# A change to a kernel

A Trainium2 kernel in Tile for eight cores. Each change is traced through the code before it is run; then its result is given, and at the end why.

## The inputs

From the reference program:

~~~python
D_MODEL = 1024
BATCH = 1
SEQ = 512
DEPTH = 1
N_META = 16
FOURIER_GROUPS = 4
FOURIER_GROUP_DIM = 128
FOURIER_WIDTH = FOURIER_GROUPS * FOURIER_GROUP_DIM
CONV_HEADS = 8
CONV_HEAD_DIM = 64
CONV_WIDTH = CONV_HEADS * CONV_HEAD_DIM
CONV_TAPS = 3
N_BRANCHES = 2
D_FF = 2816
RMS_EPS = 1e-6
IN_COLS = FOURIER_WIDTH + 3 * CONV_WIDTH + N_BRANCHES * D_MODEL
DILATED_PATTERNS = ((128, 1), (512, 4), (2048, 16))
N_GROUPS = len(DILATED_PATTERNS)
HEADS_PER_GROUP = 4
N_HEADS_A = N_GROUPS * HEADS_PER_GROUP
HEAD_DIM = 128
QKV_WIDTH = N_HEADS_A * HEAD_DIM
ATTN_OUT = HEADS_PER_GROUP * HEAD_DIM
CONV_DIM = D_MODEL
CONV_WIDTH_2 = 31
FFN_CONV_WIDTH = 3
N_BUCKETS = 32
MAX_DISTANCE = 2048
IN_WIDTH = 3 * QKV_WIDTH + 2 * CONV_DIM + 2 * D_MODEL
LN_EPS = 1e-5
NEG_INF = -1e30
_drawn_inputs = setup_float32
def setup_float32(seed=0):
    out = dict(first_inputs(seed))
    for name, value in second_inputs(seed + 1).items():
        if name != "x":
            out[name + "_2"] = value
    return out
def setup_float32(seed=0):
    import zlib
    import numpy as np
    out = dict(_drawn_inputs(seed))
    spreads = {}
    factors = {'b_gates': 8.0,
     'conv_b_mix': 7.19,
     'g_mix_post': 3.018,
     'g_ffn_pre': 2.872,
     'conv_b_ffn': 5.981,
     'g_ffn_post': 14.79,
     'b_gate_2': 38.48,
     'conv_ln_b_2': 55.926,
     'ffn_conv_b_2': 23.197,
     'rel_bias_2': 3.258,
     'conv_dw_b_2': 31.187,
     'conv_ln_g_2': 23.206,
     'norm_mix_pre_2': 4.672,
     'norm_mix_post_2': 17.342,
     'norm_ffn_pre_2': 4.257,
     'norm_ffn_post_2': 19.8}
    for name, (base, spread) in spreads.items():
        noise = np.random.default_rng([zlib.crc32(name.encode()), seed]).standard_normal(out[name].shape)
        drawn = base * np.exp(spread * noise) if base else spread * noise
        out[name] = __import__('jax').numpy.asarray(drawn.astype(out[name].dtype))
    for name, factor in factors.items():
        out[name] = (out[name] * factor).astype(out[name].dtype)
    return out
def setup_inputs():
    return {k: jnp.asarray(v).astype(jnp.bfloat16) for k, v in setup_float32(0).items()}
~~~

## The kernel

This version passes the check below. Parts that the changes do not touch are left out, as marked.

~~~python
import numpy as np
import ml_dtypes
import concourse.bass as bass
from concourse import mybir
from concourse.libnrt import ArmIdentity
from concourse.replica_groups import get_dma_mask_from_physical, get_hbm_peer
BF = mybir.dt.bfloat16
F32 = mybir.dt.float32
HF = mybir.dt.float16
I32 = mybir.dt.int32
ALU = mybir.AluOpType
ACTF = mybir.ActivationFunctionType
AX = mybir.AxisListType
ET = mybir.EngineType
D = 1024
L1 = 528
NEG = -1e30
GROUP = [list(range(8))]
def input_shard_spec():
    return {
        "w_down": (None, ("core_a", "core_b", "hbm"), None),
        "w_down_2": (None, ("core_a", "core_b", "hbm"), None),
    }
def _bf(a):
    return np.ascontiguousarray(np.asarray(a, np.float32)).astype(ml_dtypes.bfloat16)
def _dft_tables():
    c = np.arange(128)
    ang = 2 * np.pi * ((c[:, None] * c[None, :]) % 128) / 128
    feat = np.concatenate([np.cos(ang), np.sin(ang)], 1) / np.sqrt(128.0)
    t = np.arange(L1)
    seq = np.zeros((2, L1, 2, 264))
    for hf in range(2):
        tp = (15 + 64 * np.arange(8)[:, None] + 33 * hf + np.arange(33)[None, :]).reshape(-1)
        a = 2 * np.pi * ((t[:, None] * tp[None, :]) % L1) / L1
        seq[hf, :, 0] = np.cos(a) / np.sqrt(L1)
        seq[hf, :, 1] = -np.sin(a) / np.sqrt(L1)
    return feat.astype(np.float16), seq.reshape(2 * L1, 528).astype(np.float16)
def _bucket(dist):
    d = np.maximum(dist, 1).astype(np.float32)
    large = 16 + (np.log(d / np.float32(16)) / np.float32(np.log(2048 / 16)) * np.float32(16)).astype(np.int32)
    large = np.minimum(large, 31)
    return np.where(dist < 16, dist, large)
def _bias_tables():
    dist = 543 - np.arange(800)
    valid = dist >= 0
    b = _bucket(np.maximum(dist, 0))
    onehot = np.zeros((32, 800))
    onehot[b[valid], np.arange(800)[valid]] = 1.0
    mask = np.full((3, 800), NEG)
    mask[0][valid & (dist <= 128)] = 0.0
    mask[1][valid & (dist % 4 == 0)] = 0.0
    mask[2][valid & (dist % 16 == 0)] = 0.0
    return _bf(onehot), _bf(mask)
def kernel(tc, ins, outs):
    nc = tc.nc
    out = outs[0]
    pid = nc.partition_id()
    hf = pid % 2
    g4 = pid // 2
    feat_np, seq_np = _dft_tables()
    onehot_np, mask_np = _bias_tables()
# ... lines 62 to 66 left out
    bvec_d = nc.dram_tensor("bvec_scratch", [3, 768], BF)
    sb = tc.sbuf_pool(name="sb", bufs=1)
    psp = tc.psum_pool(name="ps", bufs=8)
    with sb as P, psp as PS, tc.manual_schedule(engines={ET.Activation, ET.Pool, ET.SP}):
        def T(shape, dt, name, tag=None):
            return P.tile(shape, dt, name=name, tag=tag or name)
        def bank(dt=F32):
            return PS.tile([128, 512 if dt == F32 else 1024], dt, name="bank", tag="bank")
        mm = nc.tensor.matmul
        V = nc.vector
        A = nc.scalar
        G = nc.gpsimd
        def bc(ap, shape):
            return ap.to_broadcast(shape)
        NP, ND = 11, 14
        def after(dma, gate):
            tc.add_manual_dep(
                dma.ins, gate.ins.name,
                mybir.DependencyInfo(mybir.DependencyClass.Sync, mybir.DependencyReason.DATA),
                reason="keep prefetch behind the exchange",
            )
        tick = T([128, 8], F32, "tick")
        nticks = [0]
        def mark():
            i = nticks[0]
            nticks[0] += 1
            return G.memset(tick[:, i:i + 1], 0.0)
        def win(base, steps):
            return bass.AP(base.tensor, base.offset, [list(base.ap[0])] + [list(q) for q in steps])
        def r8(name):
            return ins[name][0].rearrange("(k p) -> k p", p=128)
        LNEXP = "natural_log_exp_and_others"
        A.preload_act_table_set(LNEXP)
# ... lines 100 to 113 left out
        identf = T([128, 128], F32, "identf")
        def warm(src, n, cols):
            ps = bank()
            for _ in range(n):
                mm(ps[:, :cols], onesh[:], src, start=True, stop=True)
        xt = T([128, 5, D], BF, "xt", "xt")
        x2 = ins["x"][0]
        vg = T([8, 128], BF, "vg")
        nc.scalar.dma_start(out=idf[:], in_=ident_d[:, :])
        nc.sync.dma_start(out=xt[:, 0, :], in_=x2[0:128, :])
        nc.scalar.dma_start(out=xt[0:16, 4, :], in_=ins["meta_tokens"][:, :])
        for i in range(1, 4):
            nc.sync.dma_start(out=xt[:, i, :], in_=x2[128 * i:128 * i + 128, :])
        G.dma_start(out=vg[:], in_=r8("g_mix_pre"))
        warm(win(onesh[:], [(0, 4), (1, 128)]), 8, 512)
        def wcols(t, src, off, n):
            return nc.sync.dma_start(
                out=t, in_=src[:, bass.ds(off, n)].rearrange("(k p) n -> p k n", p=128)
            )
        w1 = ins["w_in"][0]
        w1s = {}
        w1t = T([128, 8, 768], BF, "w1t", "w1t")
# ... lines 136 to 141 left out
        v0 = T([6, 128], BF, "v0")
        G.dma_start(out=v0[0:2, :], in_=ins["b_gates"][0, bass.ds(pid * 256, 256)].rearrange("(a p) -> a p", p=128))
        G.dma_start(out=v0[2:5, :], in_=ins["conv_w_mix"][0][:, bass.ds(g4 * 128, 128)])
        G.dma_start(out=v0[5:6, :], in_=ins["conv_b_mix"][:, bass.ds(g4 * 128, 128)])
        G.dma_start(out=feat[:], in_=feat_d[:, :])
        wcols(w1s["v"], w1, g4 * 128 + 1536, 128)
        wcols(w1s["b"], w1, g4 * 128 + 1024, 128)
        nc.sync.dma_start(
            out=seq[:, 0:4], in_=seq_d[bass.ds(hf * L1, 512), :].rearrange("(i p) (a t) -> p i a t", p=128, a=2)
        )
        nc.sync.dma_start(
            out=seq[0:16, 4], in_=seq_d[bass.ds(hf * L1 + 512, 16), :].rearrange("p (a t) -> p a t", a=2)
        )
        wcols(w1t[:, :, 512:768], w1, pid * 256 + 2048, 256)
        def wfull(src, kt, name, tag, parts=2):
            t = T([128, kt, D], BF, name, tag)
            w = D // parts
            for q in range(parts):
                d = nc.sync.dma_start(out=t[:, :, w * q:w * q + w], in_=src[:, w * q:w * q + w].rearrange("(k p) n -> p k n", p=128))
                if q == 0:
                    first = d
            return t, first
        def wup_load(src, name):
            t = T([128, 8, 2, 352], BF, name, "wup")
            first = None
            for a in range(2):
                d = nc.sync.dma_start(
                    out=t[:, :, a, :],
                    in_=src[:, bass.ds(pid * 352 + 2816 * a, 352)].rearrange("(k p) n -> p k n", p=128),
                )
                first = first or d
            return t, first
        def wdown_load(src, name):
            t = T([128, 3, D], BF, name, "wdown")
            d = nc.sync.dma_start(out=t[:, 0:2, :], in_=src[0:256, :].rearrange("(k p) n -> p k n", p=128))
            nc.sync.dma_start(out=t[0:96, 2, :], in_=src[256:352, :])
            return t, d
        wc, _ = wfull(ins["w_conv_out"][0], 4, "wc", "w4b")
        xo = T([66, D], BF, "xo")
        V.memset(xo[64:66, :], 0.0)
        nc.sync.dma_start(out=xo[0:1, :], in_=ins["meta_tokens"][15:16, :])
        nc.sync.dma_start(out=xo[1:65, :], in_=x2[bass.ds(pid * 64, 64), :])
        wf, _ = wfull(ins["w_fourier"][0], 4, "wf", "w4a")
        relb = T([32, 12], BF, "relb")
        nc.sync.dma_start(out=relb[:], in_=ins["rel_bias_2"][:, :])
        onehot = T([32, 768], BF, "onehot")
        nc.sync.dma_start(out=onehot[:], in_=onehot_d[:, bass.ds(32 - hf * 32, 768)])
        bmask = T([3, 768], BF, "bmask", "qT")
        nc.sync.dma_start(out=bmask[:], in_=bmask_d[:, bass.ds(32 - hf * 32, 768)])
        gnames = ["g_mix_post", "g_ffn_pre", "g_ffn_post", "norm_mix_pre_2", "norm_mix_post_2", "norm_ffn_pre_2",
                  "norm_ffn_post_2", "conv_ln_g_2", "conv_ln_b_2"]
        v1a = T([24, 128], BF, "v1a")
        v1b = T([82, 128], BF, "v1b")
        for i in range(3):
            G.dma_start(out=v1a[8 * i:8 * i + 8, :], in_=r8(gnames[i]))
        def convvec(wn, bn, name, eng):
            v = T([8, 352], BF, name)
            w = ins[wn][0][:, bass.ds(pid * 352, 3168)]
            for a in range(2):
                eng.dma_start(out=v[3 * a:3 * a + 3, :], in_=w[:, 2816 * a:2816 * a + 352])
            b = ins[bn][0, bass.ds(pid * 352, 3168)]
            eng.dma_start(out=v[6:8, :], in_=bass.AP(b.tensor, b.offset, [[2816, 2], [1, 352]]))
            return v
        v2a = convvec("conv_w_ffn", "conv_b_ffn", "v2a", G)
        wo1 = T([128, 8, D], BF, "wo1", "w8")
        def wo1_piece(q):
            sl = slice(256 * q, 256 * q + 256)
            return nc.sync.dma_start(out=wo1[:, :, sl], in_=ins["w_out"][0][:, sl].rearrange("(k p) n -> p k n", p=128))
        wo1_piece(0)
        wo1_piece(1)
        for i in range(3, 9):
            nc.sync.dma_start(out=v1b[8 * i - 24:8 * i - 16, :], in_=r8(gnames[i]))
        nc.sync.dma_start(out=v1b[48:79, :], in_=ins["conv_dw_w_2"][0][:, bass.ds(pid * 128, 128)])
        nc.sync.dma_start(out=v1b[79:80, :], in_=ins["conv_dw_b_2"][:, bass.ds(pid * 128, 128)])
        nc.sync.dma_start(out=v1b[80:82, :], in_=ins["b_gate_2"][0, bass.ds(pid * 256, 256)].rearrange("(a p) -> a p", p=128))
        class Exchange:
            def __init__(self, dsts, mode):
                self.dsts, self.n = dsts, 0
                self.mode = [mode] * len(dsts) if isinstance(mode, str) else mode
                self.incs = {}
            def __enter__(self):
                self.cm = tc.collective(replica_groups=GROUP, shared_outs=list(self.dsts), sems=len(self.dsts))
                self.cc = self.cm.__enter__()
                return self
            def __exit__(self, *e):
                return self.cm.__exit__(*e)
            def send(self, i, src):
                kw = {"rearrange": "R p S f -> S p R f"} if self.mode[i] == "a2a" else {"repeat": "R p f -> S p R f"}
                self.incs[i] = self.cc.remote_dma_broadcast_einops(self.dsts[i], src, remote_sem=self.cc.sems[i], **kw)
            def send_pair(self, i, src, slot):
                for arm in tc.SwitchCoreId([ET.Pool], n=128):
                    peer = get_hbm_peer(arm.pa)
                    dst = slot(arm.logical % 2)
                    own = get_dma_mask_from_physical(arm.pa.phys, arm.pa.phys)
                    for to, rid, mask in ((peer.peer_pid, peer.peer_routing_id, peer.peer_dma_mask), (arm.pa.pnc, arm.pa.rid, own)):
                        self.cc.remote_dma(dst, src, remote_sem=self.cc.sems[i], pid=to, routing_id=rid, dma_engine_mask=mask)
                    self.incs[i] = peer.peer_dma_mask.bit_count() + own.bit_count()
            def send_root(self, parts):
                place = {a.logical: a.pa for a in (ArmIdentity(k, n=128) for k in range(128))}
                for arm in tc.SwitchCoreId([ET.Pool], n=128):
                    rank = arm.logical % 8
                    base = arm.logical - rank
                    route = [get_dma_mask_from_physical(place[base + r].phys, place[base].phys) for r in range(8)]
                    to = place[base]
                    for i, src, slot in parts:
                        self.cc.remote_dma(slot(rank), src, remote_sem=self.cc.sems[i], pid=to.pnc, routing_id=to.rid,
                                           dma_engine_mask=route[rank])
                    if rank == 0:
                        for i, _, _ in parts:
                            self.cc.wait_inc(self.cc.sems[i], sum(m.bit_count() for m in route), acquire=[self.dsts[i]])
            def wait(self, i):
                self.cc.wait_inc(self.cc.sems[i], self.incs[i], acquire=[self.dsts[i]])
        def transpose_vec(src, rows, cols, name):
            ps = bank(BF)
            nc.tensor.transpose(ps[:cols, :rows], src, ident[:rows, :rows])
            t = T([128, rows], F32, name)
            V.tensor_copy(t[:cols, :], ps[:cols, :rows])
            return t
# ... lines 260 to 267 left out
        def squares(tiles):
            for i in tiles:
                n = 128 if i < 4 else 16
                A.activation(junk[:n, :], xt[:n, i, :], ACTF.Square, accum_out=ss[:n, i:i + 1])
# ... lines 272 to 280 left out
        for dt in range(8):
            if dt in (2, 5, 7):
                A.activation(hT[:, dt, 0:528], pst8[dt][:, 0:528], ACTF.Copy, scale=cg0[:, dt:dt + 1])
            else:
                V.tensor_scalar(hT[:, dt, 0:528], pst8[dt][:, 0:528], cg0[:, dt:dt + 1], None, ALU.mult)
        for k in range(8):
            V.tensor_copy(hTw[:, k], win(hT[:, k, bass.ds(hf * 33 + 14, 483)], [(64, 8), (1, 35)]))
        squares((3,))
        lns = T([128, 5], F32, "lns")
# ... lines 290 to 292 left out
        for i in range(5):
            n = 128 if i < 4 else 16
            V.tensor_scalar(dg[:n, i, :n], ident[:n, :n], rst0[:n, i:i + 1], None, ALU.mult)
        uT = T([128, L1], HF, "uT", "ubuf0")
        psu = []
# ... lines 298 to 302 left out
        def cvb(nm, a, n):
            ps = bank()
            w = n * 8
            for k in range(8):
                mm(ps[:, :w], w1s[nm][:, k, :], hTw[:, k, :, a:a + n], start=k == 0, stop=k == 7)
            return ps[:, :w].rearrange("p (s f) -> p s f", s=8)
# ... lines 309 to 321 left out
        rsw = T([128, 8, 35], F32, "rsw", "tD")
        V.tensor_copy(rsw[:], win(rsb[:, bass.ds(hf * 33 + 14, 483)], [(64, 8), (1, 35)]))
        rsw2 = T([128, 8, 35], F32, "rsw2", "tA")
        G.tensor_tensor(rsw2[:], rsw[:], rsw[:], ALU.mult)
# ... lines 326 to 352 left out
        def gv(name):
            i = gnames.index(name)
            return c1a[:, 8 * i:8 * i + 8] if i < 3 else c1b[0][:, 8 * i - 24:8 * i - 16]
        e1 = T([128, 8, 165], HF, "e1")
        e1f = T([128, 8, 33], HF, "e1f")
        with Exchange([e1[:], e1f[:]], "a2a") as ex:
# ... lines 359 to 364 left out
                    gt = T([128, 4, 66], F32, "gt%d%d" % (gi, h), ("tB", "resB")[h])
                    V.tensor_tensor(gt[:], ps[:, :264].rearrange("p (s f) -> p s f", s=4),
                                    win(rsb[:, 15 + 256 * h:15 + 256 * h + 258], [(64, 4), (1, 66)]), ALU.mult)
                    A.activation(s1[:, 4 * h:4 * h + 4, 33 + 66 * gi:99 + 66 * gi], gt[:], ACTF.Sigmoid, bias=c0[:, gi:gi + 1])
            A.preload_act_table_set(LNEXP)
            ex.send(0, s1[:])
            res = T([128, 8, 66], F32, "res", "resA")
            for q in range(2):
                ps = bank(BF)
                for d4 in range(4):
                    dt = 4 * q + d4
                    nc.tensor.transpose(ps[:, 66 * d4:66 * d4 + 66], xo[:, 128 * dt:128 * dt + 128], ident[:66, :66])
                V.tensor_copy(res[:, 4 * q:4 * q + 4, :], ps[:, :264].rearrange("p (a b) -> p a b", a=4))
            psy = bank()
            for i in range(5):
                n = 128 if i < 4 else 16
                for a in range(2):
                    mm(psy[:, :264], pq[:n, i, 128 * a:128 * a + 128], seq[:n, i, a, :], start=(i == 0 and a == 0), stop=(i == 4 and a == 1))
            V.tensor_copy(s1f[:], psy[:, :264].rearrange("p (s f) -> p s f", s=8))
            ex.send(1, s1f[:])
            mk = mark()
            ex.wait(0)
            ex.wait(1)
        for q in (2, 3):
            dma = wo1_piece(q)
            if q == 2:
                after(dma, mk)
        wup1, _ = wup_load(ins["w_up"][0], "wup1")
        v2b = convvec("ffn_conv_w_2", "ffn_conv_b_2", "v2b", nc.sync)
        def stat(sq, n, eps, name, dt=HF):
            ps = bank()
            for k in range(8):
                mm(ps[:, :n], onesh[:], sq[:, k, :], start=k == 0, stop=k == 7)
            st = T([128, n], F32, name + "s", "std%d" % n)
            A.activation(st[:], ps[:, :n], ACTF.Ln, bias=eps[:], scale=1.0 / D)
            rs = T([128, n], dt, name + "r", "rstd%d%s" % (n, "" if dt == HF else "f"))
            A.activation(rs[:], st[:], ACTF.Exp, scale=-0.5)
            return rs
        def half_copy(r, n, name):
            t = T([128, 8, n], HF, name, "r16")
            A.activation(t[:], r, ACTF.Copy)
            return t
        def blocks(n):
            return ((0, 17), (17, 16), (33, 17), (50, 16)) if n == 66 else ((0, 16), (16, 16), (32, 16), (48, 16))
        def eblock(e, n, b):
            o, w = blocks(n)[b]
            return e[:, 64 * o:64 * (o + w)].rearrange("p (r k f) -> p r k f", r=8, k=8)
        def norm_boundary(groups, n, gpost, gpre, res_in, res16, ex, dst, name):
            with tc.manual_schedule(engines={ET.DVE}):
                sq = T([128, 8, n], BF, name + "sq", "sq")
                t1 = T([128, 8, n], HF, name + "t1", "tC")
                for d0, dn, y in groups:
                    sl = slice(d0, d0 + dn)
                    A.activation(sq[:, sl, :], y, ACTF.Square)
                    V.tensor_tensor(t1[:, sl, :], y, bc(gpost[:, sl].unsqueeze(2), [128, dn, n]), ALU.mult)
                rs = stat(sq, n, eps6, name)
                warm(sq[:].rearrange("p a b -> p (a b)")[:, :512], 4, 512)
                sq2 = T([128, 8, n], BF, name + "sq2", "sq2")
                r16 = T([128, 8, n], HF, name + "r16", "t2h")
                hg = T([128, 8, n], HF, name + "hg", "tD")
                hs = (slice(0, 4), slice(4, 8))
                for sl in hs:
                    V.tensor_tensor(t1[:, sl], t1[:, sl], bc(rs[:].unsqueeze(1), [128, 4, n]), ALU.mult)
                for sl in hs:
                    V.tensor_tensor(r16[:, sl], t1[:, sl], res16[:, sl], ALU.add)
                    if sl.start == 0:
                        A.activation(sq2[:, sl], r16[:, sl], ACTF.Square)
                    else:
                        V.tensor_tensor(sq2[:, sl], r16[:, sl], r16[:, sl], ALU.mult)
                    G.tensor_tensor(hg[:, sl], r16[:, sl], bc(gpre[:, sl].unsqueeze(2), [128, 4, n]), ALU.mult)
                rs2 = stat(sq2, n, eps6, name + "b")
                warm(sq2[:].rearrange("p a b -> p (a b)")[:, :512], 4, 512)
                for b, (o, w) in enumerate(blocks(n)):
                    d = dst[:, 8 * o:8 * (o + w)]
                    V.tensor_tensor(d.rearrange("p (k f) -> p k f", k=8), hg[:, :, o:o + w], bc(rs2[:, o:o + w].unsqueeze(1), [128, 8, w]), ALU.mult)
                    ex.send(b, d)
                    warm(d, 5, 8 * w)
                new = T([128, 8, n], F32, name + "res", {"n1": "resB", "n3": "resA", "n5": "resB"}[name])
                V.tensor_tensor(new[:], t1[:], res_in, ALU.add)
                return new
        def tok_mm(w, kts, rhs, n, split=False, grouped=False, at=None):
            banks = [bank(), bank()]
            if split:
                for ps in banks:
                    mm(ps[:, :4 * n], zeros[:], onesh[:, 0:1].to_broadcast([128, 4 * n]), start=True, stop=False)
            for ks in (range(0, 4), range(4, 8)) if split else (range(kts),):
                for dt in range(8):
                    if at and at[0] == dt:
                        at[1]()
                    c = n * (dt % 4)
                    for k in ks:
                        mm(banks[dt // 4][:, c:c + n], w[:, k, 128 * dt:128 * dt + 128], rhs(k), start=not split and k == 0,
                           stop=k == kts - 1 and (not split or dt % 4 == 3))
            halves = [ps[:, :4 * n].rearrange("p (a b) -> p a b", a=4) for ps in banks]
            return halves if not grouped else [(0, 4, halves[0]), (4, 4, halves[1])]
        def gather_pieces(t):
            n = t.shape[-1] // 64
            return [t[:, 64 * o:64 * (o + w)].rearrange("p (r f) -> p r f", r=8) for o, w in blocks(n)]
        res16 = half_copy(res[:], 66, "res16")
        yb = tok_mm(wc, 4, lambda k: e1[:, 2 * k:2 * k + 2, 0:33], 66)
        ya = tok_mm(wf, 4, lambda k: e1f[:, 2 * k:2 * k + 2, :], 66)
        mg1 = T([128, 8, 66], HF, "mg1", "mg")
        ma = T([128, 8, 66], HF, "ma1", "tA")
        mb = T([128, 8, 66], HF, "mb1", "tB")
        def gview(e, lo, n, branch, h):
            return e[:, 4 * branch + 2 * h:4 * branch + 2 * h + 2, lo:lo + 2 * n].rearrange("p r (a f) -> p r a f", a=2)
        def pairs(ap):
            return ap.rearrange("p (r a) f -> p r a f", a=2)
# ... lines 473 to 475 left out
        for h in range(2):
            sl = slice(4 * h, 4 * h + 4)
            V.tensor_tensor(pairs(ma[:, sl, :]), gview(e1, 33, 66, 0, h), pairs(ya[h]), ALU.mult)
            V.tensor_tensor(mg1[:, sl, :], ma[:, sl, :], mb[:, sl, :], ALU.add)
        mx = tok_mm(wo1, 8, lambda k: mg1[:, k, :], 66, grouped=True)
        h2 = T([128, 8 * 66], HF, "h2", "hs")
        e2 = T([128, 64 * 66], HF, "e2", "big_e")
        with Exchange(gather_pieces(e2), "ag") as ex:
            r1 = norm_boundary(mx, 66, gv("g_mix_post"), gv("g_ffn_pre"), res[:], res16, ex, h2, "n1")
            mk = mark()
            A.preload_act_table_set("gelu_apprx_tanh_and_others")
            for b in range(4):
                ex.wait(b)
        msz = (128, 128, 96)
        def ffn_vecs(v, name):
            c = T([128, 3, 8], F32, name)
            for i, n in enumerate(msz):
                ps = bank(BF)
                nc.tensor.transpose(ps[:n, :8], v[:, 128 * i:128 * i + n], ident[:8, :8])
                V.tensor_copy(c[:n, i, :], ps[:n, :8])
            dgf = T([96, 6, 96], HF, name + "dg")
            for j in range(6):
                V.tensor_scalar(dgf[:, j, :], ident[:96, :96], c[:96, 2, j:j + 1], None, ALU.mult)
            return c, dgf
        tapw = lambda k: c1b[0][:, 48 + k:49 + k]
        diag = T([128, NP, 128], BF, "diag", "w1t")
        bv = T([3, 768], BF, "bv")
        vecs = {}
        def block1_tables():
            vecs["a"] = ffn_vecs(v2a, "c2a")
            c1b.append(transpose_vec(v1b[:], 82, 128, "c1b"))
            V.tensor_scalar(c1b[0][:, 32:48], c1b[0][:, 32:48], 0.25, None, ALU.mult)
            V.tensor_scalar(c1b[0][:, 48:79], c1b[0][:, 48:79], 0.5, None, ALU.mult)
            V.tensor_scalar(c1b[0][:, 80:82], c1b[0][:, 80:82], 0.5, None, ALU.mult)
            for h in range(2):
                ps = bank()
                rel3 = win(relb[:, bass.ds(g4, 9)], [(4, 3)])
                mm(ps[:3, :384], rel3, onehot[:, 384 * h:384 * h + 384], start=True, stop=True)
                V.tensor_tensor(bv[:, 384 * h:384 * h + 384], ps[:3, :384], bmask[:, 384 * h:384 * h + 384], ALU.add)
        wdn1, dma = wdown_load(ins["w_down"][0], "wdn1")
        after(dma, mk)
        w2 = ins["w_in_2"][0]
        w2k = T([128, 8, 3, 128], BF, "w2k")
        w2v = T([128, 8, 3, 128], BF, "w2v")
        w2r = {nm: T([128, 8, 128], BF, "w2" + nm) for nm in ("cv", "cg")}
        w2g = T([128, 8, 256], BF, "w2g")
        w2q = T([128, 8, 3, 128], BF, "w2q", "w4b")
        for nm, off in (("cg", 5632), ("cv", 4608)):
            wcols(w2r[nm][:], w2, pid * 128 + off, 128)
        def bias_tables():
            nc.sync.dma_start(out=bvec_d[:, :], in_=bv[:])
        KR = {(0, 0): (0, 256), (0, 1): (0, 256), (0, 2): (0, 256), (1, 0): (0, 512), (1, 1): (0, 512), (1, 2): (0, 512)}
        btab = {}
        for (t, g), (k0, kn) in KR.items():
            bt = T([128, kn], BF, "bt%d%d" % (t, g))
            btab[t, g] = bt
        def mid_ffn1():
            block1_tables()
            bias_tables()
            wcols(w2g[:], w2, pid * 256 + 6656, 256)
            for g in range(3):
                wcols(w2k[:, :, g, :], w2, g4 * 128 + (1536 + 512 * g), 128)
        def late_loads(gate):
            for g in range(3):
                d = wcols(w2q[:, :, g, :], w2, g4 * 128 + 512 * g, 128)
                if g == 0:
                    after(d, gate)
            for (t, g), (k0, kn) in KR.items():
                o = 288 - 256 * t + k0
                base = bvec_d[g:g + 1, o:o + 1]
                nc.sync.dma_start(out=btab[t, g][:], in_=bass.AP(base.tensor, base.offset, [[64, 4], [1, 32], [1, kn]]))
        def ffn(wup, wdn, e, evac, vkey, name, mid, side):
            n = e.shape[-1] // 64
            fT = T([128, 3, 512], HF, name + "f", "fT")
            bufs = {}
            psu = {}
            def up_block(i, b):
                m = msz[i]
                o, w = blocks(n)[b]
                eb = eblock(e, n, b)
                if b % 2 == 0:
                    psu[i] = [bank(), bank()]
                for a in range(2):
                    v = psu[i][a][:m, :4 * n].rearrange("p (r f) -> p r f", r=8)[:, :, o - n // 2 * (b // 2):][:, :, :w]
                    for k in range(8):
                        mm(v, wup[:, k, a, 128 * i:128 * i + m], eb[:, :, k, :], start=k == 0, stop=k == 7)
            def up_evac(i, q):
                for a in range(2):
                    if q == 0:
                        bufs[i, a] = T([128, 514], HF, name + "buf%d%d" % (i, a), "ubuf%d" % (2 * (i % 2) + a))
                    evac(bufs[i, a], psu[i][a], msz[i], q)
            def up(i, q):
                up_block(i, 2 * q)
                up_block(i, 2 * q + 1)
                up_evac(i, q)
            acc = {}
            def taps(i):
                m = msz[i]
                for a in range(2):
                    buf = bufs[i, a]
                    cc = cvec[:, i, :]
                    ac = T([128, 512], F32, name + "acc%d%d" % (i, a), "uacc%d" % (2 * (i % 2) + a))
                    G.tensor_scalar(ac[:m, :], buf[:m, 0:512], cc[:m, 3 * a:3 * a + 1], cc[:m, 6 + a:7 + a], ALU.mult, ALU.add)
                    V.scalar_tensor_tensor(ac[:m, :], buf[:m, 1:513], cc[:m, 3 * a + 1:3 * a + 2], ac[:m, :], ALU.mult, ALU.add)
                    V.scalar_tensor_tensor(ac[:m, :], buf[:m, 2:514], cc[:m, 3 * a + 2:3 * a + 3], ac[:m, :], ALU.mult, ALU.add)
                    acc[i, a] = ac
            def glu(i):
                m = msz[i]
                ge = T([128, 512], HF, name + "ge%d" % i, "ge%d" % (i % 2))
                A.activation(ge[:m, :], acc[i, 0][:m, :], ACTF.Gelu_apprx_tanh)
                V.tensor_tensor(fT[:m, i, :], ge[:m, :], acc[i, 1][:m, :], ALU.mult)
            def last(i):
                m = msz[i]
                pcs = []
                for a in range(2):
                    pc = bank()
                    for j in range(3):
                        mm(pc[:m, :512], dgf[:m, 3 * a + j, :m], bufs[i, a][:m, j:j + 512], start=j == 0, stop=j == 2)
                    pcs.append(pc)
                ge = T([128, 512], HF, name + "ge%d" % i, "ge%d" % (i % 2))
                A.activation(ge[:m, :], pcs[0][:m, :], ACTF.Gelu_apprx_tanh, bias=cvec[:m, i, 6:7])
                V.scalar_tensor_tensor(fT[:m, i, :], pcs[1][:m, :], cvec[:m, i, 7:8], ge[:m, :], ALU.add, ALU.mult)
            mid()
            cvec, dgf = vecs[vkey]
            up_block(0, 0)
            up_block(1, 0)
            for i in range(2):
                up_block(i, 1)
                up_evac(i, 0)
            up(0, 1)
            taps(0)
            up(1, 1)
            up(2, 0)
            glu(0)
            taps(1)
            up(2, 1)
            last(2)
            glu(1)
            extra = side()
            A.preload_act_table_set(LNEXP)
            sd = T([128, 8, 8, 64], HF, name + "sd", "xt")
            rd = T([128, 8, 512], HF, name + "rd", "big_r")
            PC = ((0, 2), (2, 2), (4, 2), (6, 1), (7, 1))
            with Exchange([rd[:, :, 64 * d0:64 * (d0 + dn)] for d0, dn in PC], "a2a") as ex:
                for dt in range(8):
                    for s0, sn in ((0, 8),) if dt < 7 else ((0, 4), (4, 4)):
                        ps = bank()
                        for i in range(3):
                            m = msz[i]
                            mm(ps[:, :64 * sn], wdn[:m, i, 128 * dt:128 * dt + 128], fT[:m, i, 64 * s0:64 * (s0 + sn)], start=i == 0, stop=i == 2)
                        src = ps[:, :64 * sn].rearrange("p (s f) -> p s f", s=sn)
                        if dt % 2 == 0 or s0:
                            A.activation(sd[:, s0:s0 + sn, dt, :], src, ACTF.Copy)
                        else:
                            V.tensor_copy(sd[:, s0:s0 + sn, dt, :], src)
                    for i, (d0, dn) in enumerate(PC):
                        if d0 + dn == dt + 1:
                            ex.send(i, sd[:, :, d0:d0 + dn, :].rearrange("p s k f -> p s (k f)"))
                mk = mark()
                groups = []
                for i, (d0, dn) in enumerate(PC):
                    ex.wait(i)
                    if i == 0:
                        warm(sd[:, 0, 0:4, :].rearrange("p k f -> p (k f)"), 3, 256)
                    ps = bank()
                    for r in range(8):
                        mm(ps[:, :64 * dn], identh[:], rd[:, r, 64 * d0:64 * (d0 + dn)], start=r == 0, stop=r == 7)
                    groups.append((d0, dn, ps[:, :64 * dn].rearrange("p (a b) -> p a b", a=dn)))
            return groups, mk, extra
        def evac1(buf, ps, m, q):
            v = ps[:m, :264].rearrange("p (s f) -> p s f", s=8)
            o = buf[:m, 1:513].rearrange("p (s f) -> p s f", s=8)
            if q == 0:
                A.activation(o[:, :, 0:32], v[:, :, 1:33], ACTF.Copy)
                A.activation(buf[:m, 0:1], v[:, 0, 0:1], ACTF.Copy)
            else:
                A.activation(o[:, :, 32:64], v[:, :, 0:32], ACTF.Copy)
                A.activation(buf[:m, 513:514], ident[:m, 0:1], ACTF.Copy, scale=0.0)
        def evac2(buf, ps, m, q):
            v = ps[:m, :256].rearrange("p (s f) -> p s f", s=8)
            A.activation(buf[:m, 2:514].rearrange("p (s f) -> p s f", s=8)[:, :, 32 * q:32 * q + 32], v, ACTF.Copy)
            if q == 0:
                A.activation(buf[:m, 0:2], ident[:m, 0:2], ACTF.Copy, scale=0.0)
        def r1h_of():
            for k in range(NP):
                G.tensor_scalar(diag[:, k, :], ident[:], tapw(k), 0.0, ALU.mult, ALU.add)
            return half_copy(r1[:, :, 1:65], 64, "r1h")
        def mid_ffn2():
            vecs["b"] = ffn_vecs(v2b, "c2b")
        f1, mk, r1h = ffn(wup1, wdn1, e2, evac1, "a", "f1", mid_ffn1, r1h_of)
        for g in range(3):
            d = wcols(w2v[:, :, g, :], w2, g4 * 128 + (3072 + 512 * g), 128)
            if g == 0:
                after(d, mk)
        h3 = T([128, 8 * 64], HF, "h3", "hs")
        e4 = T([128, 64 * 64], HF, "e4", "big_e")
        with Exchange(gather_pieces(e4), "ag") as ex:
            r2 = norm_boundary(f1, 64, gv("g_ffn_post"), gv("norm_mix_pre_2"), r1[:, :, 1:65], r1h, ex, h3, "n3")
            mk = mark()
            A.preload_act_table_set("exp_and_others")
            for b in range(4):
                ex.wait(b)
        late_loads(mk)
        wpw = T([128, 8, D], BF, "wpw", "w8b")
        wat = T([128, 4, D], BF, "wat", "w4a")
        wo2 = T([128, 8, D], BF, "wo2", "w8")
        def quarters(t, src, qs, gate=None):
            for n, q in enumerate(qs):
                d = nc.sync.dma_start(out=t[:, :, 256 * q:256 * q + 256], in_=src[0][:, 256 * q:256 * q + 256].rearrange("(k p) n -> p k n", p=128))
                if n == 0 and gate is not None:
                    after(d, gate)
        quarters(wpw, ins["conv_pw_w_2"], (0, 1))
        def proj(w, rhs, n=512):
            ps = bank()
            for k in range(8):
                mm(ps[:, :n], w(k), rhs(k), start=k == 0, stop=k == 7)
            return ps
        e4b = e4[:].rearrange("p (b r k f) -> p b r k f", b=4, r=8, k=8)
        full = lambda k: e4b[:, :, :, k, :].rearrange("p b r f -> p r b f")
        s5c = T([128, 8, 64], HF, "s5c")
        s5g = T([128, 8, 128], HF, "s5g", "s1")
# ... lines 697 to 715 left out
        for b in range(2):
            V.tensor_copy(hq[:, :, :, 16 * b:16 * b + 16].rearrange("p k r f -> p r k f"), win(e4[:, bass.ds(hf * 2048 + 1024 * b, 1024)], [(128, 8), (16, 8), (1, 16)]))
        accD = T([128, 512], F32, "accD", "uacc1")
        accE = T([128, 512], F32, "accE", "fT")
# ... lines 720 to 722 left out
        def pool_taps(n):
            for _ in range(n):
                k = ptaps.pop(0)
                first = k == NP + ND
                G.tensor_scalar((accP if first else tmpP)[:], cb[:, k:k + 512], tapw(k), 0.0, ALU.mult, ALU.add)
                if not first:
                    G.tensor_tensor(accP[:], accP[:], tmpP[:], ALU.add)
# ... lines 730 to 733 left out
        def dve_taps(n):
            for _ in range(n):
                if dtaps:
                    k = dtaps.pop(0)
                    ac = (accD, accE)[(k - NP) % 2]
                    V.scalar_tensor_tensor(ac[:], cb[:, k:k + 512], tapw(k), ac[:], ALU.mult, ALU.add)
# ... lines 740 to 743 left out
        for g in range(3):
            ps = proj(lambda k: w2k[:, k, g, :], lambda k: hq[:, k].rearrange("p r f -> p (r f)"), 256)
            A.activation(kvs[:, 256 * g:256 * g + 256], ps[:, :256], ACTF.Copy)
        for i in range(2):
            ps = proj(lambda k: hq[:, k, 4 * i:4 * i + 4, :].rearrange("p r f -> p (r f)"), lambda k: w2v[:, k].rearrange("p g n -> p (g n)"), 384)
            A.activation(kvs[:, 768 + 384 * i:1152 + 384 * i], ps[:, :384], ACTF.Copy)
        r2h = half_copy(r2[:], 64, "r2h")
        ex = Exchange([kv[:], e5c[:], e5g[:], e5o[:]], ["pair", "a2a", "a2a", "a2a"])
        ex.__enter__()
        ex.send_pair(0, kvs[:], lambda h: kv[:, h, :])
        mk = mark()
        quarters(wpw, ins["conv_pw_w_2"], (2, 3), mk)
        pool_taps(len(ptaps))
        psc = bank()
# ... lines 758 to 763 left out
        ex.send(1, s5c[:])
        mk = mark()
        quarters(wat, ins["w_attn_out_2"], (0, 1, 2, 3), mk)
        quarters(wo2, ins["w_out_2"], (0, 1, 2, 3))
        for g in range(3):
            ps = proj(lambda k: w2q[:, k, g, :], lambda k: hq[:, k].rearrange("p r f -> p (r f)"), 256)
            A.activation(qT[:, g, :], ps[:, :256], ACTF.Copy, scale=float(128 ** -0.5))
        ex.wait(0)
# ... lines 772 to 787 left out
        def negmax(t):
            ngm = T([128, 1], F32, "ngm%d" % t)
            V.tensor_reduce(ngm[:], sc[t][1][:], AX.X, ALU.max, negate=True)
            sc[t] = (sc[t][0], ngm, T([128, 3], F32, "sums%d" % t), [])
        def exps(t, gs):
            banks, ngm, sums, prs = sc[t]
            for g in gs:
                k0, kn = KR[t, g]
                pr = T([128, 512], HF, "pr%d%d" % (t, g), ("pr%d" % g) if t == 0 else ("ge0", "ge1", "ubuf0")[g])
                A.activation(pr[:, :kn], banks[g][:, :kn], ACTF.Exp, bias=ngm[:], accum_out=sums[:, g:g + 1])
                prs.append(pr)
        def recip(t):
            den = T([128, 1], F32, "den%d" % t)
            V.reduce_sum(den[:], sc[t][2][:], AX.X)
            rden = T([128, 1], F32, "rden%d" % t)
            V.reciprocal(rden[:], den[:])
            rdens[t] = rden
        rdens, obs = {}, {}
        keys = {t: [(g, b // (1 + t), b % (1 + t)) for g in range(3) for b in range(KR[t, g][1] // 128)] for t in range(2)}
        def trans(t, g):
            n0 = sum(KR[t, gg][1] // 128 for gg in range(g))
            pr = sc[t][3][g]
            kn = KR[t, g][1]
            pst = bank(HF)
            nk = kn // 128
            for b in range(nk):
                nc.tensor.transpose(pst[:, 128 * b:128 * b + 128], pr[:, 128 * b:128 * b + 128], identh[:])
            V.tensor_copy(ptt[:, 6 * t + n0:6 * t + n0 + nk, :], pst[:, :kn].rearrange("p (a b) -> p a b", a=nk))
        def pvmm(t):
            tiles = keys[t]
            po = bank()
            for i, (g, q, rt) in enumerate(tiles):
                v0 = 768 + 384 * rt + 128 * g
                mm(po[:, :128], ptt[:, 6 * t + i, :], kv[:, q, v0:v0 + 128], start=i == 0, stop=i == len(tiles) - 1)
            ob = T([128, 128], HF, "ob%d" % t)
            V.tensor_scalar(ob[:], po[:, :128], rdens[t][:], 0.5, ALU.mult, ALU.mult)
            obs[t] = ob
        def outt(t):
            pot = bank(HF)
            nc.tensor.transpose(pot[:, :128], obs[t][:], identh[:])
            V.tensor_copy(s5o[:, 4 * t:4 * t + 4, :], pot[:, :128].rearrange("p (s f) -> p s f", s=4))
        def gates(i, ks, ps):
            for k in ks:
                mm(ps[:, :], w2g[:, k, 128 * i:128 * i + 128], full(k), start=k == 0, stop=k == 7)
        def gate_tanh(i, ps):
            A.activation(s5g[:, :, 64 * i:64 * i + 64], ps[:, :].rearrange("p (s f) -> p s f", s=8), ACTF.Tanh,
                         bias=c1b[0][:, 80 + i:81 + i], scale=0.5)
# ... lines 835 to 867 left out
        def ln_scale(sl, eng):
            eng.tensor_tensor(xg[:, sl], xg[:, sl], bc(rsc[:].unsqueeze(1), [128, 4, 64]), ALU.mult)
            eng.tensor_tensor(xg[:, sl], xg[:, sl], bc(gv("conv_ln_b_2")[:, sl].unsqueeze(2), [128, 4, 64]), ALU.add)
        def ln_silu(sl):
            V.scalar_tensor_tensor(cs[:, sl], th[:, sl], 1.0, xg[:, sl], ALU.add, ALU.mult)
        def newton(it):
            V.tensor_tensor(nt[:], nv[:], ny[:], ALU.mult)
            yield
            V.tensor_tensor(nt[:], nt[:], ny[:], ALU.mult)
            yield
            V.scalar_tensor_tensor((rsc if it == 1 else ny)[:], nt[:], 1.5, ny[:], ALU.subtract, ALU.mult)
            yield
# ... lines 880 to 882 left out
        for g, _ in enumerate(newton(0)):
            trans(0, g)
        gates(0, range(5, 8), pg0)
        for i, _ in enumerate(newton(1)):
# ... lines 887 to 906 left out
        pvmm(1)
        yc2 = tok_mm(wpw, 8, lambda k: cs[:, k, :], 64, at=(3, lambda: outt(1)))
        tail.__exit__(None, None, None)
        ex.send(3, s5o[:])
        mk = mark()
        wup2, first = wup_load(ins["w_up_2"][0], "wup2")
        after(first, mk)
        wdn2, _ = wdown_load(ins["w_down_2"][0], "wdn2")
        ex.wait(2)
        mg2 = T([128, 8, 64], HF, "mg2", "mg")
        ma2 = T([128, 8, 64], HF, "ma2", "tA")
        mb2 = T([128, 8, 64], HF, "mb2", "tB")
        for h in range(2):
            sl = slice(4 * h, 4 * h + 4)
            V.scalar_tensor_tensor(pairs(mb2[:, sl, :]), gview(e5g, 0, 64, 1, h), 1.0, pairs(yc2[h]), ALU.add, ALU.mult)
        ex.wait(3)
        ex.__exit__(None, None, None)
        ya2 = tok_mm(wat, 4, lambda k: e5o[:, 2 * k:2 * k + 2, :], 64)
        for h in range(2):
            sl = slice(4 * h, 4 * h + 4)
            V.scalar_tensor_tensor(pairs(ma2[:, sl, :]), gview(e5g, 0, 64, 0, h), 1.0, pairs(ya2[h]), ALU.add, ALU.mult)
            V.tensor_tensor(mg2[:, sl, :], ma2[:, sl, :], mb2[:, sl, :], ALU.add)
        mx2 = tok_mm(wo2, 8, lambda k: mg2[:, k, :], 64, True, True)
        h4 = T([128, 8 * 64], HF, "h4", "hs")
        e6 = T([128, 64 * 64], HF, "e6", "big_e")
        with Exchange(gather_pieces(e6), "ag") as ex:
            r3 = norm_boundary(mx2, 64, gv("norm_mix_post_2"), gv("norm_ffn_pre_2"), r2[:], r2h, ex, h4, "n5")
            A.preload_act_table_set("gelu_apprx_tanh_and_others")
            for b in range(4):
                ex.wait(b)
        ef = T([64, 8 * D], BF, "ef", "w8")
        def residual_rows():
            G.memset(ef[:], 0.0)
            t = T([64, D], F32, "rT", "w8b")
            for h in range(2):
                ps = bank()
                for d4 in range(4):
                    nc.tensor.transpose(ps[:64, 128 * d4:128 * d4 + 128], r3[:, 4 * h + d4, :], identf[:])
                V.tensor_copy(t[:, 512 * h:512 * h + 512], ps[:64, :])
            return t
        f2, _, rT = ffn(wup2, wdn2, e6, evac2, "b", "f2", mid_ffn2, residual_rows)
        fin = T([64, D], BF, "fin", "xo")
        parts = (slice(0, 256), slice(256, 512), slice(512, 1024))
        efs = [ef[:, 8 * c.start:8 * c.stop].rearrange("p (r f) -> p r f", r=8) for c in parts]
        with Exchange(efs, "ag") as ex:
            sq = T([128, 8, 64], BF, "n7sq", "sq")
            t1 = T([128, 8, 64], HF, "n7t1", "tC")
            gpost = gv("norm_ffn_post_2")
            pst = [bank(HF), bank(HF)]
            pss = bank()
            for d0, dn, y in f2:
                sl = slice(d0, d0 + dn)
                A.activation(sq[:, sl, :], y, ACTF.Square)
                V.tensor_tensor(t1[:, sl, :], y, bc(gpost[:, sl].unsqueeze(2), [128, dn, 64]), ALU.mult)
                for k in range(d0, d0 + dn):
                    mm(pss[:64, :1], sq[:, k, :], onesh[:, 0:1], start=k == 0, stop=k == 7)
                for k in range(d0, d0 + dn):
                    nc.tensor.transpose(pst[k // 4][:64, 128 * (k % 4):128 * (k % 4) + 128], t1[:, k, :], identh[:])
            ln7 = T([64, 1], F32, "ln7")
            A.activation(ln7[:], pss[:64, :1], ACTF.Ln, bias=eps6[:64], scale=1.0 / D)
            rs7 = T([64, 1], F32, "rs7")
            A.activation(rs7[:], ln7[:], ACTF.Exp, scale=-0.5)
            for h in range(2):
                for a, b in ((0, 256), (256, 512)) if h == 0 else ((0, 512),):
                    V.scalar_tensor_tensor(fin[:, 512 * h + a:512 * h + b], pst[h][:64, a:b], rs7[:], rT[:, 512 * h + a:512 * h + b], ALU.mult, ALU.add)
            ex.send_root([(i, fin[:, cols], lambda r, i=i: efs[i][:, r]) for i, cols in enumerate(parts)])
        for i, cols in enumerate(parts):
            (nc.scalar if i == 1 else nc.sync).dma_start(out=out[0].rearrange("(r p) f -> p r f", p=64)[:, :, cols], in_=efs[i])
~~~

## The check

Each version is built for the chip and then run in the instruction-level simulator with its race detector on. The run must end, and the outputs must be finite and agree with the reference within bounds. A version can fail by a data race, a semaphore race, a deadlock, NaN or inf, wrong values, a read of memory that it has not written, or a refusal by the build. The simulator fills memory that was never written with NaN and refuses most reads of bytes that still belong to an earlier tile. Tile gives a tile its slot at its first write; tiles of one tag take their slots in the order in which the code first writes them, while other ready work may be reordered; a deadlock over slots is found when the kernel is built.

## Change 1, to the kernel above

~~~diff
--- before.py
+++ after.py
@@ -209,11 +209,6 @@
             return nc.sync.dma_start(out=wo1[:, :, sl], in_=ins["w_out"][0][:, sl].rearrange("(k p) n -> p k n", p=128))
         wo1_piece(0)
         wo1_piece(1)
-        for i in range(3, 9):
-            nc.sync.dma_start(out=v1b[8 * i - 24:8 * i - 16, :], in_=r8(gnames[i]))
-        nc.sync.dma_start(out=v1b[48:79, :], in_=ins["conv_dw_w_2"][0][:, bass.ds(pid * 128, 128)])
-        nc.sync.dma_start(out=v1b[79:80, :], in_=ins["conv_dw_b_2"][:, bass.ds(pid * 128, 128)])
-        nc.sync.dma_start(out=v1b[80:82, :], in_=ins["b_gate_2"][0, bass.ds(pid * 256, 256)].rearrange("(a p) -> a p", p=128))
         class Exchange:
             def __init__(self, dsts, mode):
                 self.dsts, self.n = dsts, 0
@@ -390,6 +385,11 @@
             if q == 2:
                 after(dma, mk)
         wup1, _ = wup_load(ins["w_up"][0], "wup1")
+        for i in range(3, 9):
+            nc.sync.dma_start(out=v1b[8 * i - 24:8 * i - 16, :], in_=r8(gnames[i]))
+        nc.sync.dma_start(out=v1b[48:79, :], in_=ins["conv_dw_w_2"][0][:, bass.ds(pid * 128, 128)])
+        nc.sync.dma_start(out=v1b[79:80, :], in_=ins["conv_dw_b_2"][:, bass.ds(pid * 128, 128)])
+        nc.sync.dma_start(out=v1b[80:82, :], in_=ins["b_gate_2"][0, bass.ds(pid * 256, 256)].rearrange("(a p) -> a p", p=128))
         v2b = convvec("ffn_conv_w_2", "ffn_conv_b_2", "v2b", nc.sync)
         def stat(sq, n, eps, name, dt=HF):
             ps = bank()
@@ -438,7 +438,8 @@
                     d = dst[:, 8 * o:8 * (o + w)]
                     V.tensor_tensor(d.rearrange("p (k f) -> p k f", k=8), hg[:, :, o:o + w], bc(rs2[:, o:o + w].unsqueeze(1), [128, 8, w]), ALU.mult)
                     ex.send(b, d)
-                    warm(d, 5, 8 * w)
+                    if b < 2:
+                        warm(d, 5, 8 * w)
                 new = T([128, 8, n], F32, name + "res", {"n1": "resB", "n3": "resA", "n5": "resB"}[name])
                 V.tensor_tensor(new[:], t1[:], res_in, ALU.add)
                 return new
@@ -502,11 +503,11 @@
         bv = T([3, 768], BF, "bv")
         vecs = {}
         def block1_tables():
-            vecs["a"] = ffn_vecs(v2a, "c2a")
             c1b.append(transpose_vec(v1b[:], 82, 128, "c1b"))
             V.tensor_scalar(c1b[0][:, 32:48], c1b[0][:, 32:48], 0.25, None, ALU.mult)
             V.tensor_scalar(c1b[0][:, 48:79], c1b[0][:, 48:79], 0.5, None, ALU.mult)
             V.tensor_scalar(c1b[0][:, 80:82], c1b[0][:, 80:82], 0.5, None, ALU.mult)
+        def bias_vectors():
             for h in range(2):
                 ps = bank()
                 rel3 = win(relb[:, bass.ds(g4, 9)], [(4, 3)])
@@ -544,7 +545,7 @@
                 o = 288 - 256 * t + k0
                 base = bvec_d[g:g + 1, o:o + 1]
                 nc.sync.dma_start(out=btab[t, g][:], in_=bass.AP(base.tensor, base.offset, [[64, 4], [1, 32], [1, kn]]))
-        def ffn(wup, wdn, e, evac, vkey, name, mid, side):
+        def ffn(wup, wdn, e, evac, vkey, name, early, mid, side):
             n = e.shape[-1] // 64
             fT = T([128, 3, 512], HF, name + "f", "fT")
             bufs = {}
@@ -595,13 +596,14 @@
                 ge = T([128, 512], HF, name + "ge%d" % i, "ge%d" % (i % 2))
                 A.activation(ge[:m, :], pcs[0][:m, :], ACTF.Gelu_apprx_tanh, bias=cvec[:m, i, 6:7])
                 V.scalar_tensor_tensor(fT[:m, i, :], pcs[1][:m, :], cvec[:m, i, 7:8], ge[:m, :], ALU.add, ALU.mult)
-            mid()
+            early()
             cvec, dgf = vecs[vkey]
             up_block(0, 0)
             up_block(1, 0)
             for i in range(2):
                 up_block(i, 1)
                 up_evac(i, 0)
+            mid()
             up(0, 1)
             taps(0)
             up(1, 1)
@@ -660,9 +662,12 @@
             for k in range(NP):
                 G.tensor_scalar(diag[:, k, :], ident[:], tapw(k), 0.0, ALU.mult, ALU.add)
             return half_copy(r1[:, :, 1:65], 64, "r1h")
-        def mid_ffn2():
+        def early_ffn1():
+            vecs["a"] = ffn_vecs(v2a, "c2a")
+            bias_vectors()
+        def early_ffn2():
             vecs["b"] = ffn_vecs(v2b, "c2b")
-        f1, mk, r1h = ffn(wup1, wdn1, e2, evac1, "a", "f1", mid_ffn1, r1h_of)
+        f1, mk, r1h = ffn(wup1, wdn1, e2, evac1, "a", "f1", early_ffn1, mid_ffn1, r1h_of)
         for g in range(3):
             d = wcols(w2v[:, :, g, :], w2, g4 * 128 + (3072 + 512 * g), 128)
             if g == 0:
@@ -944,7 +949,7 @@
                     nc.tensor.transpose(ps[:64, 128 * d4:128 * d4 + 128], r3[:, 4 * h + d4, :], identf[:])
                 V.tensor_copy(t[:, 512 * h:512 * h + 512], ps[:64, :])
             return t
-        f2, _, rT = ffn(wup2, wdn2, e6, evac2, "b", "f2", mid_ffn2, residual_rows)
+        f2, _, rT = ffn(wup2, wdn2, e6, evac2, "b", "f2", early_ffn2, lambda: None, residual_rows)
         fin = T([64, D], BF, "fin", "xo")
         parts = (slice(0, 256), slice(256, 512), slice(512, 1024))
         efs = [ef[:, 8 * c.start:8 * c.stop].rearrange("p (r f) -> p r f", r=8) for c in parts]
~~~

### Trace

**Step 1. Hunks in order.**
- Hunk 1: nine DMAs into `v1b` [82, 128] (rows 0-47, 48-78, 79, 80-81) leave the early SP stream.
- Hunk 2: the same nine reappear on SP, after `wo1_piece(2)`, `wo1_piece(3)` and the `wup1` load, before `v2b`.
- Hunk 3: `warm(d, 5, 8 * w)` in `norm_boundary` runs only for `b < 2`, so two "bank" tiles fewer per call.
- Hunk 4: `block1_tables` loses `ffn_vecs(v2a, "c2a")`; its `bv` loop becomes `bias_vectors`.
- Hunks 5 and 6: `ffn` gains `early`; `early()` runs first, and `mid()` moves behind the q=0 evacuations of i=0 and i=1.
- Hunk 7: `early_ffn1` makes `vecs["a"]` and `bv`; `early_ffn2` makes `vecs["b"]`.
- Hunk 8: the second call passes `early_ffn2, lambda: None`.

**Step 2. Is every row of `v1b` written before its first read?**
For i=3 the slice is 0:8, for i=5 it is 16:24, for i=8 it is 40:48. Then 48:79 takes 31 rows, 79:80 one, 80:82 two: 82 in all. The printed reader is `transpose_vec(v1b[:], 82, 128, "c1b")`, called through `mid_ffn1`, later in the code than hunk 2. `T` gives `v1b` its own tag, so its later first write meets no other tile. Lines 326-352 and 359-364 are not shown; the printed code fills `c1b` only from `block1_tables`, so nothing printed reads these bytes in between.

**Step 3. Can SP now be stuck ahead of these loads?**
`wo1_piece(2)` is gated by `after(dma, mk)`, where `mk` is a Pool memset issued after `ex.send(1, s1f[:])` and before `ex.wait(0)`. That memset needs nothing from `v1b`, `wup1` or `c1b`. The sends need `s1` and `s1f`, and `psy` reads `pq` and `seq`; the printed loads of `seq` precede on SP. No cycle forms. `wup1` is the first tile of tag "wup", so it waits for no release.

**Step 4. Does anything use `c1b[0]` before the moved `mid()`?**
`gv(name)` takes `c1a` for i < 3. Boundary n1 uses `g_mix_post` (0) and `g_ffn_pre` (1): both `c1a`. Inside the first `ffn`, between `early()` and `mid()`, stand `up_block` and `up_evac`; `evac1` uses `ident` and no vector. `tapw(k)` first runs in `r1h_of`, called by `side()` after `last(2)`. Boundary n3 uses `gv("norm_mix_pre_2")` after the whole `ffn`. The append has happened by each use, and the scales 0.25, 0.5, 0.5 on columns 32:48, 48:79, 80:82 still follow the transpose in one function.

**Step 5. Are `cvec`, `dgf` and the new names bound?**
`early()` precedes `cvec, dgf = vecs[vkey]`. For "a", `early_ffn1` sets `vecs["a"]` from `v2a`, loaded on Pool far above. For "b", `early_ffn2` reads `v2b`, loaded on SP right after the moved block. Signature: wup, wdn, e, evac, vkey, name, early, mid, side, nine parameters. The two calls pass nine each, and the `lambda: None` accepts the empty call. `bias_vectors` is defined before `early_ffn1` runs.

**Step 6. Is `bv` written before the DRAM store reads it?**
`bias_vectors` runs in `early()`: h=0 writes columns 0:384, h=1 writes 384:768. The store `dma_start(out=bvec_d[:, :], in_=bv[:])` is issued in `mid_ffn1`, later in the trace, so the read-after-write edge on `bv` is recorded. Operands are unchanged: `rel3` comes from `relb[:, ds(g4, 9)]`, with g4 at most 3 reaching column 12 of 12; one PSUM input, `ps[:3, :384]`, and one SBUF input, `bmask`, go to VectorE. The store still precedes `late_loads`. `bmask` shares tag "qT", but `qT` is written only after e4, well after `bv`.

**Step 7. PSUM slots around the new `mid()`.**
Tag "bank" has 8 slots. In ffn1, `early()` takes 3 + 2 short banks. `up_block(0, 0)` takes two, `up_block(1, 0)` two: four live. The two evacuations read all four. `block1_tables` takes one for the transpose, then `up(0, 1)` takes two and `up(1, 1)` two: nine from the first pair, so the ninth needs a slot freed. The first pair is freed by ScalarE's `up_evac(0, 0)`. ScalarE order is evac(0,0), evac(1,0), evac(0,1), evac(1,1). Does evac(0,0) wait on anything later? It needs `up_block(0, 0)` and `up_block(0, 1)`, both before the ninth bank, and `ubuf0`, whose earlier tile `uT` belongs to block one's first half. No cycle over slots.

**Step 8. Could the c1b transpose hold TensorE against something that needs TensorE?**
It waits for the `v1b` DMAs. Ahead of them on SP are the `wo1` pieces and `wup1`, none of which depends on ffn1's matmuls. After them come `wdn1` (gated on n1's `mk`), `w2cg`, `w2cv`, and only then the `bv` store. The `bv` store depends on `bias_vectors`, now ahead of the up matmuls. The DVE copy of the transpose needs only that bank. This closes on the DMA chain of step 3.

**Step 9. Do the fresh neighbours in PSUM collide?**
The transpose goes to its own bank while `psu` pairs are being read by ScalarE. Different live tiles hold different banks, and a reused bank is reached only after its last reader. In each `psu` bank, `up_block(0, 1)` starts a group after block 0's group finished at k=7. The Trainium skill's PSUM page says a start clears bits and not data, so block 0's values stay.

**Step 10. Removed warm matmuls.**
Those with b=2 and b=3 only read `d` and wrote a bank that nobody reads. The send `ex.send(b, d)` depends on the VectorE write of `d`, not on the warm. Reuse of tag "hs" by `h3` and `h4` still has to follow the sends' reads, which are accessors of the tile. TensorE's own wait on `d` went with the removal. A dropped filler may cost clock speed, but changes no number.

**Step 11. Empty middle in ffn2.**
After q=0 evacuation nothing is inserted. `early_ffn2` emits exactly what `mid_ffn2` did, at the same spot. `evac2` writes columns 0:2 by a zero scale and 2:514 in two halves, as before. `send_root` plays no part.

**Step 12. Weighing.**
No fault was found. The riskiest new access is the read of `v1b` by the late transpose: its writes now come after the first exchange. It is closed by the position of the nine DMAs ahead of `block1_tables`, with every one of the 82 rows covered and their gate independent of ffn1. The slot count with the transpose in mid-ffn is closed by `up_evac(0, 0)`. What remains uncertain is only a hidden use of `v1b` in an omitted line. The forecast is that the version should pass.

Verdict before the run: it passes the check (chance of passing: 92 in 100).

### Result

The version passed the check.

## Why change 1 passed

A near version read memory that it had not written, or went out of bounds:

~~~text
concourse.bass_interp.WorkerFailure: Worker process crashed during simulation: 3 (exit code 1), 4 (exit code 1), 5 (exit code 1), 7 (exit code 1)
Worker 3 raised RuntimeError: Attempt to read data for sbuf tensor bv_708 (id: 77) accessed memory that's uninitialized
(The other workers' errors are in this exception's `raised`, and on stderr.)
~~~

From that version to this one:

~~~diff
--- before.py
+++ after.py
@@ -508,4 +508,5 @@
             V.tensor_scalar(c1b[0][:, 48:79], c1b[0][:, 48:79], 0.5, None, ALU.mult)
             V.tensor_scalar(c1b[0][:, 80:82], c1b[0][:, 80:82], 0.5, None, ALU.mult)
+        def bias_vectors():
             for h in range(2):
                 ps = bank()
@@ -532,4 +533,5 @@
         def mid_ffn1():
             block1_tables()
+            bias_tables()
             wcols(w2g[:], w2, pid * 256 + 6656, 256)
             for g in range(3):
@@ -663,5 +665,5 @@
         def early_ffn1():
             vecs["a"] = ffn_vecs(v2a, "c2a")
-            bias_tables()
+            bias_vectors()
         def early_ffn2():
             vecs["b"] = ffn_vecs(v2b, "c2b")
~~~

The easiest thing to break was the order of `bv`'s writer and its reader, because the change splits one helper across `early()` and `mid()`. In `ffn`, `early()` runs first. `early_ffn1` calls `bias_vectors()`, whose two trips write `bv[:, 0:384]` and `bv[:, 384:768]`. Only after the q=0 evacuations does `mid()` run `bias_tables()`, which issues `nc.sync.dma_start(out=bvec_d[:, :], in_=bv[:])`. The write is thus traced before the read, and Tile orders the two.

The near version kept the loop inside `block1_tables()`, called from `mid_ffn1`, yet called `bias_tables()` from `early_ffn1`. The store came ahead of both writes in the code, so no edge could make it wait for them. The simulator reported a read of `bv_708` as "memory that's uninitialized", and that store is the only printed read of `bv`. The three edits move the writes to `early()` and the store to `mid()`.

The message names only the unwritten read, and the order of the calls shows the rule behind it: the data dependency that Tile itself draws here between two accesses to one tile points only to the access traced earlier, so the writer must precede the reader in traced order. The moved `v1b` loads keep to it as well: 48 + 31 + 1 + 2 = 82 rows, all issued before `transpose_vec(v1b[:], 82, 128, "c1b")`.

On a chip. No chip run of this version is shown, and a pass in the simulator leaves that open.

The trace in hindsight. The forecast was right. Step 6 decided it: it placed both halves of `bv` in `early()` and the store in `mid_ffn1`, the very order that the near version broke. Recounted and holding: nine moved DMAs, 82 rows, nine parameters, 4 + 1 + 2 + 2 = 9 banks, and column 12 as the exclusive end of `relb`. Step 8's list of what follows the moved loads on SP leaves out the three ungated loads of `v2b`, which stand before `wdn1` and do not alter its conclusion. Step 12 calls the `v1b` read the riskiest access; the near version's failure was in `bv`, which step 6 had already closed. Steps 2 and 12 leave open a reader of `v1b` in left-out lines; the pass settles that for the simulator. It also settles the slot cycle of step 7, since the build would have found one. The lost warm matmuls' effect on speed is not run.

To carry over. When a helper is split between an early and a later callback, list each buffer's writer and reader by the callback they now sit in, and check that every write is traced before a DMA that stores the buffer.
